# A change to a kernel

A Trainium2 kernel in raw Bass. Each change is traced through the code before it is run; then its result is given, and at the end why.

## The inputs

From the reference program:

~~~python
D_MODEL = 1024
BATCH = 1
SEQ = 256
DEPTH = 2
BLOCK = 128
EPS = 1e-6
ROPE_BASE = 10000.0
MLA_HEADS = 8
MLA_NOPE = 64
MLA_ROPE = 32
MLA_V = 64
MLA_Q_RANK = 384
MLA_KV_RANK = 256
SB_HEADS = 8
SB_DIM = 64
RET_HEADS = 8
RET_DK = 64
RET_DV = 64
BRANCH_WIDTH = 512
N_BRANCH = 3
D_FF = 4 * D_MODEL
IN_SIZES = (MLA_Q_RANK, MLA_KV_RANK, MLA_ROPE,
            SB_HEADS * SB_DIM, SB_HEADS * SB_DIM, SB_HEADS * SB_DIM,
            RET_HEADS * RET_DK, RET_HEADS * RET_DK, RET_HEADS * RET_DV, RET_HEADS * RET_DV,
            N_BRANCH * D_MODEL)
D_IN = sum(IN_SIZES)
HEAD_DIM = 64
GROUP_W = D_MODEL // 4
MIX_W = 4 * GROUP_W
DIFF_HEADS = GROUP_W // HEAD_DIM
DIFF_QK_DIM = HEAD_DIM // 2
CONV_W = GROUP_W
CONV_KERNEL = 31
GMLP_HEADS = GROUP_W // HEAD_DIM
GMLP_W = GROUP_W
CHUNK = 128
FOX_HEADS = GROUP_W // HEAD_DIM
FOX_W = GROUP_W
D_FF_2 = ((8 * D_MODEL // 3 + 127) // 128) * 128
Q_BLOCK = 128
N_MOD = 9
NEG_INF = -1e30
DIFF_Q0 = 0
GMLP0 = CONV0 + 2 * CONV_W
def setup_inputs(seed=0):
    out = dict(first_inputs(seed))
    for name, value in second_inputs(seed + 1).items():
        if name != "x":
            out[name + "_2"] = value
    return out
def setup_inputs(seed=0):
    import zlib
    import numpy as np
    out = dict(_drawn_inputs(seed))
    spreads = {}
    factors = {'mla_q_norm_g': 8.0,
     'mla_kv_norm_g': 8.0,
     'ret_norm_g': 7.299,
     'final_norm_g': 2.767,
     'diff_qk_g_2': 8.0,
     'diff_lambda_2': 8.0,
     'diff_out_g_2': 7.388,
     'conv_b_2': 8.0,
     'conv_norm_g_2': 7.107,
     'conv_norm_b_2': 35.542,
     'gmlp_norm_g_2': 8.0,
     'gmlp_norm_b_2': 40.193,
     'gmlp_bs_2': 3.734,
     'fox_qk_g_2': 8.0,
     'fox_fb_2': 33.44}
    for name, (base, spread) in spreads.items():
        noise = np.random.default_rng([zlib.crc32(name.encode()), seed]).standard_normal(out[name].shape)
        drawn = base * np.exp(spread * noise) if base else spread * noise
        out[name] = __import__('jax').numpy.asarray(drawn.astype(out[name].dtype))
    for name, factor in factors.items():
        out[name] = (out[name] * factor).astype(out[name].dtype)
    return out
~~~

## The kernel

This version passes the check below. Parts that the changes do not touch are left out, as marked.

~~~python
import math
import numpy as np
import concourse.bass as bass
from concourse import mybir
F32 = mybir.dt.float32
F32R = mybir.dt.float32r
I32 = mybir.dt.int32
ACT = mybir.ActivationFunctionType
ALU = mybir.AluOpType
AX = mybir.AxisListType
P = 128
T = 256
# ... lines 13 to 25 left out
ADA_W = 9 * D // ADA_Q
# ... lines 27 to 49 left out
GROUPS1 = (
    [("n1", "A"), ("cq01", "A"), ("cq2kv0", "A"), ("kv1pe", "A"), ("rq0", "A"), ("rq1", "A"), ("rk0", "A"), ("rk1", "A"),
     ("nc", "A")] + [(f"rsw{g}", "V") for g in range(4)] + [("psw", "V")]
    + [(n, "A") for n in ("bq0", "bq1", "bk0", "bk1")]
    + [(f"uq{g}", "A") for g in range(4)] + [(f"kn{g}", "V") for g in range(4)] + [("kv0", "V"), ("kv1", "V")]
    + [(f"qsw{g}", "V") for g in range(4)]
    + [(n, "A") for n in ("bv0", "bv1", "rv0", "rv1")] + [("rg0", "V"), ("rg1", "V")]
    + [(f"g{j}", "V") for j in range(12)]
    + [("ym0", "V"), ("ym1", "V")] + [(f"b1_{j}", "V") for j in range(4)]
    + [("yv0", "A"), ("yv1", "A")] + [(f"b0_{j}", "V") for j in range(4)] + [(f"b2_{j}", "V") for j in range(4)]
    + [(f"wo{j}", "X") for j in range(4)] + [("n2", "A")]
)
for _j in range(FF_TILES):
    GROUPS1 = GROUPS1 + [(f"up{_j}", "A")]
    if _j % 4 == 0 and _j > 0:
        GROUPS1 = GROUPS1 + [(f"ada{_j // 4 - 1}", "V")]
GROUPS1 = GROUPS1 + [("ada3", "V")]
def ffn_groups(n):
    return [(f"{s}{n}_{j}", "V") for j in range(FF2_TILES) for s in ("fg", "fu")]
GROUPS2 = (
# ... lines 70 to 77 stand in the diff
LAST_USE = {"uq0": "uq1", "uq1": "uq3", "ukv": "kv1"}
LAST_USE.update({f"br{n}{h}": f"b{n}_{2 * h + 1}" for n in range(3) for h in range(2)})
class Plan:
    def __init__(self, chunks, groups, x_before=0):
        self.chunks = chunks
        self.index = {n: i for i, (n, _) in enumerate(chunks)}
# ... lines 84 to 88 left out
        for i, name in enumerate(self.split):
# ... lines 90 to 92 left out
            for p, k in chunks:
                if k == "p" and self.index[before] < self.index[p] <= self.index[name] - RAW:
# ... lines 95 to 105 left out
CONST = {}
# ... lines 107 to 114 left out
VEC2 = {}
_at = 0
for _n, _w in (("norm", 24), ("ada_b", MOD), ("dqk", 2), ("dout", 1), ("conv_w", 62), ("conv_b", 2), ("cng", 2), ("cnb", 2), ("fqk", 2)):
    VEC2[_n] = (_at, _w)
    _at += _w
NV2 = _at
ROW2 = {"gng": (0, 256), "gnb": (256, 256), "bs": (512, 512), "fb": (1024, 8), "lam": (1032, 128), "wsT": (1160, 512)}
NR2 = 1672
SIGNALS = (
    "angle_ready", "trig_ready", "cond_exp",
    "a_copied", "a_mla", "a_ret", "a_sb", "act_step", "comb_ready", "conv_done", "conv_exp", "conv_normed",
# ... lines 126 to 132 stand in the diff
    "y_copied", "y_ready", "yrstd_ready", "ysq_ready", "z_ready", "z_rstd", "z_sq",
)
class Machine:
    def __init__(self, nc):
        self.nc = nc
        def sb(name, cols, dt=F32):
            return nc.alloc_sbuf_tensor(name, [P, cols], dt)
# ... lines 140 to 148 left out
        self.work = sb("work", 18432)
# ... lines 150 to 154 left out
        self.v2 = sb("v2", NV2)
# ... lines 156 to 160 left out
        self.ps = [nc.alloc_psum_tensor(f"bank{b}", [P, 512], F32) for b in range(8)]
# ... lines 162 to 172 left out
        self.freed = {"A": self.sem("act_freed"), "V": self.sem("vec_freed"), "X": self.sem("x_ready")}
# ... lines 174 to 189 left out
    def bank(self, plan, name):
        return self.ps[plan.group[name] % 4]
    def const(self, name):
        at, w = CONST[name]
# ... lines 194 to 196 left out
        before = LAYERS * PLAN1.uses[s] if plan is PLAN2 else 0
# ... lines 198 to 204 left out
    def wait_full(self, eng, plan, name):
        g = plan.group[name]
        eng.wait_ge(self.bank_full[g % 4], g // 4 + 1)
    def wait_freed(self, eng, plan, name):
        e, n = plan.freed[name]
        eng.wait_ge(self.freed[e], n)
    def wait_consumed(self, eng, plan, name):
        if name in plan.group:
            self.wait_full(eng, plan, name)
        else:
            downs = [n for n in plan.split if n not in plan.group]
            eng.wait_ge(self["down_used"], downs.index(name) + 1)
def split_high(act, m, plan, l, i):
    name = plan.split[i]
    raw, (high, _) = m.raw_slot(plan, name), m.halves(plan, name)
# ... lines 220 to 222 left out
    act.activation(high[:, 0:SPLIT], raw[:, 0:SPLIT], ACT.Copy).then_inc(m["high_a"], 1)
    act.activation(high[:, SPLIT:CH], raw[:, SPLIT:CH], ACT.Copy).then_inc(m["high_b"], 1)
def split_low_pool(pool, m, plan, l, i):
# ... lines 226 to 228 left out
    pool.tensor_tensor(low[:, 0:SPLIT], raw[:, 0:SPLIT], high[:, 0:SPLIT].bitcast(F32),
                       ALU.subtract).then_inc(m.raw_done[plan.index[name] % RAW], 1)
def split_low_vector(dve, m, plan, l, i):
# ... lines 232 to 234 left out
    dve.tensor_tensor(low[:, SPLIT:CH], raw[:, SPLIT:CH], high[:, SPLIT:CH].bitcast(F32),
                      ALU.subtract).then_inc(m.raw_done[plan.index[name] % RAW], 1)
# ... lines 237 to 239 left out
class Steps:
    def __init__(self, eng, sem):
        self.eng, self.sem, self.n = eng, sem, 0
    def __call__(self, ins):
        self.n += 1
        ins.then_inc(self.sem, 1)
        self.eng.wait_ge(self.sem, self.n)
# ... lines 247 to 252 left out
def softplus(act, m, step, to, z):
    step(act.activation(to, z, ACT.Abs))
    step(act.activation(to, to, ACT.Exp, scale=-1.0))
    act.activation(to, to, ACT.Ln, bias=1.0).then_inc(m["softplus_done"], 1)
def log_sigmoid(dve, m, to, z, n):
    dve.wait_ge(m["softplus_done"], n)
    return dve.scalar_tensor_tensor(to, z, 0.0, to, ALU.min, ALU.subtract)
def norm_square(act, m, k, j):
# ... lines 261 to 263 left out
    act.activation(sq_tiles(m)[:, c], m.x[:, c], ACT.Square).then_inc(m["sq_ready"], 1)
# ... lines 265 to 267 left out
def norm_scale(act, m, plan, k, name):
    m.wait_full(act, plan, name)
    act.activation(rms(m), m.bank(plan, name)[:, 0:T], ACT.Ln, bias=m.small[:, 0:1], scale=1.0 / D).then_inc(m.freed["A"], 1)
    m.wait_freed(act, plan, name)
    act.activation(rms(m), rms(m), ACT.Exp, scale=-0.5).then_inc(m["rstd_ready"], 1)
def norm_high(act, m, k, shift):
    for j in range(4):
        act.wait_ge(m["ht_ready"], 8 * k + 2 * j + 2)
        for t in (2 * j, 2 * j + 1):
            c = slice(t * T, (t + 1) * T)
            if shift is None:
                act.activation(m.hH[:, c], h_temp(m)[:, c], ACT.Copy).then_inc(m["hH_ready"], 1)
# ... lines 280 to 319 left out
def pe_tile(pe, m, plan, l, name, ft, h_wait=None):
# ... lines 321 to 333 left out
def pe_pair(pe, m, plan, l, name, h_wait=None):
# ... lines 335 to 359 left out
def hidden_high(act, m, j, count):
# ... lines 361 to 363 left out
    act.activation(m.uH[:, c], hidden(m, j), ACT.Copy).then_inc(m["uH_ready"], 1)
# ... lines 365 to 373 left out
def pool_layer_end(pool, m, n):
# ... lines 375 to 377 left out
    first = m.layer_sems[0].num
    pool.sem_clear(range(first, first + len(m.layer_sems)))
# ... lines 380 to 382 left out
def tiles(ap, n):
    return ap.rearrange("p (n c) -> p n c", n=n)
# ... lines 385 to 414 left out
ADA_SLOTS = 4
def ada_slot(m, i):
    at = (2 * ADA_W, 3 * ADA_W, 11264, 11264 + ADA_W)[i % ADA_SLOTS]
# ... lines 418 to 430 left out
def score_bank(m, i):
    return m.ps[4 + i % 2][:, 0:384]
# ... lines 433 to 495 left out
    plan = PLAN1
    def full(name):
        return m.bank_full[plan.group[name] % 4]
# ... lines 499 to 633 left out
def mix_high(act, m, source, pair):
    c = slice(2 * pair * T, (2 * pair + 2) * T)
    act.activation(m.hH[:, c], source(m, 2 * pair, 2), ACT.Copy).then_inc(m["mix_high"], 1)
# ... lines 637 to 648 left out
def act_layer1(act, m, l, ada):
    plan = PLAN1
    A = m.freed["A"]
    step = Steps(act, m["act_step"])
    def full(name):
        m.wait_full(act, plan, name)
        if name in plan.split_index:
            at_event(split_high, act, m, plan, l, name)
# ... lines 657 to 664 left out
    for name, t, n in (("cq01", 0, 2), ("cq2kv0", 2, 2), ("kv1pe", 4, 1)):
        full(name)
        act.activation(latent_sq(m, t, n), m.bank(plan, name)[:, 0:n * T], ACT.Square).then_inc(m["csq_ready"], 1)
        act.activation(latent(m, t, 2), m.bank(plan, name)[:, :], ACT.Copy).then_inc(A, 1)
    for g, name in enumerate(("rq0", "rq1", "rk0", "rk1")):
        full(name)
        act.activation(ret_qk(m, 2 * g, 2), m.bank(plan, name)[:, :], ACT.Copy).then_inc(A, 1)
# ... lines 672 to 674 left out
    act.activation(m.rs[:, T:2 * T], b[:, T:2 * T], ACT.Ln, bias=m.small[:, 0:1], scale=1.0 / 256).then_inc(A, 1)
    m.wait_freed(act, plan, "nc")
    act.activation(m.rs[:, :], m.rs[:, :], ACT.Exp, scale=-0.5).then_inc(m["latent_rstd"], 1)
    for g, name in enumerate(("bq0", "bq1", "bk0", "bk1")):
        full(name)
        act.activation(sb_qk(m, 2 * g, 2), m.bank(plan, name)[:, :], ACT.Copy).then_inc(A, 1)
    for g in range(4):
        name, chunk = f"uq{g}", plan.index[f"uq{g // 2}"]
        full(name)
        for i in range(2):
            ins = act.activation(mla_q(m, 2 * g + i)[0:96], m.bank(plan, name)[0:96, i * T:(i + 1) * T], ACT.Copy)
            if i == 1:
                ins.then_inc(A, 1)
            elif g % 2 == 1:
                ins.then_inc(m.raw_done[chunk % RAW], 2)
# ... lines 690 to 692 left out
    for name, v, g in (("bv0", sb_v, 0), ("bv1", sb_v, 1), ("rv0", ret_v, 0), ("rv1", ret_v, 1)):
        full(name)
        act.activation(tiles(v(m), 2)[:, :, g * T:(g + 1) * T], tiles(m.bank(plan, name)[:, :], 2), ACT.Copy).then_inc(A, 1)
# ... lines 696 to 698 left out
    for g in range(2):
        act.wait_ge(m["rg_log"], g + 1)
        act.activation(gates(m, 2 * g, 2), gates(m, 2 * g, 2), ACT.Exp).then_inc(m["rg_exp"], 1)
    for s in range(TASKS + 2):
        if SB <= s < MLA:
# ... lines 704 to 706 left out
            act.activation(z_buf(m, s), score_bank(m, s), ACT.Copy, scale=SB_SCALE).then_inc(m["sb_z"], 1)
# ... lines 708 to 717 left out
        elif MLA < s <= TASKS:
            act.wait_ge(m["turned"], s - MLA)
            act.wait_ge(m["pv_done"], s - 2)
            act.activation(a_buf(m, s - 1), m.ps[6][:, 0:384], ACT.Copy).then_inc(m["a_mla"], 1)
# ... lines 722 to 728 left out
        if s >= 3 and s % 2 == 1:
# ... lines 730 to 732 left out
            act.activation(branch_in(m, tile), m.ps[7][:, (pair % 2) * T:(pair % 2 + 1) * T], ACT.Copy).then_inc(m["y_copied"], 1)
# ... lines 734 to 739 left out
        if s >= 3 and s % 2 == 1:
            m.wait_freed(act, plan, f"g{s // 2 - 1}")
            act.activation(gates(m, s - 3, 2), gates(m, s - 3, 2), ACT.Exp).then_inc(m["gate_ready"], 1)
    for g in range(2):
        m.wait_freed(act, plan, f"ym{g}")
        act.activation(m.scratch[:, g * 512:g * 512 + 512], branch_in(m, 8 + 2 * g, 2), ACT.Square).then_inc(m["ysq_ready"], 1)
    for g in range(2):
        full(f"yv{g}")
        r = m.scratch[:, 1024 + g * 512:1536 + g * 512]
        act.activation(r, m.bank(plan, f"yv{g}")[:, :], ACT.Ln, bias=m.small[:, 0:1]).then_inc(A, 1)
# ... lines 750 to 768 left out
    for j in range(FF_TILES):
# ... lines 770 to 772 left out
        act.activation(relu_temp(m, j), m.bank(plan, f"up{j}")[:, :], ACT.Relu).then_inc(A, 1)
# ... lines 774 to 781 left out
def vec_layer1(dve, m, l):
    plan = PLAN1
    V = m.freed["V"]
    step = Steps(dve, m["vec_step"])
    step(dve.tensor_copy(m.v1[:, :], m.vec1[:, bass.ds(l * NV1, NV1)]))
    def g1(name, t=0):
        at = VEC1[name][0] + t
# ... lines 789 to 792 left out
    def full(name):
        m.wait_full(dve, plan, name)
        if name in plan.split_index:
            at_event(split_low_vector, dve, m, plan, l, name)
# ... lines 797 to 804 left out
    for g in range(4):
        full(f"rsw{g}")
        t1 = rope_temp(m, g)
        dve.tensor_tensor(tiles(t1, 2), tiles(m.bank(plan, f"rsw{g}")[:, :], 2), wide(sin_r, 2), ALU.mult).then_inc(V, 1)
        m.wait_freed(dve, plan, f"rsw{g}")
        dve.wait_ge(m["cos_done"], g + 1)
        dve.tensor_tensor(ret_qk(m, 2 * g, 2), ret_qk(m, 2 * g, 2), t1, ALU.add).then_inc(m["rope_ready"], 1)
    full("psw")
    t1 = rope_temp(m, 4)
    dve.tensor_tensor(t1[:, 0:T], m.bank(plan, "psw")[:, 0:T], sin_m, ALU.mult).then_inc(V, 1)
    m.wait_freed(dve, plan, "psw")
    dve.wait_ge(m["cos_done"], 5)
    dve.tensor_tensor(tiles(mla_k(m, 0, HEADS)[64:96], HEADS), wide(latent(m, 5)[64:96], HEADS), wide(t1[64:96, 0:T], HEADS),
                      ALU.add).then_inc(m["key_rope_ready"], 1)
# ... lines 819 to 822 left out
    for g in range(4):
        full(f"kn{g}")
        dve.tensor_copy(mla_k(m, 2 * g, 2)[0:64], m.bank(plan, f"kn{g}")[0:64, :]).then_inc(V, 1)
    for tt in range(2):
        full(f"kv{tt}")
        for i in range(2):
            ins = dve.tensor_copy(mla_v(m)[:, tt * 512 + i * T:tt * 512 + (i + 1) * T],
                                  m.bank(plan, f"kv{tt}")[:, i * T:(i + 1) * T])
            if i == 1:
                ins.then_inc(V, 1)
            elif tt == 1:
                ins.then_inc(m.raw_done[plan.index["ukv"] % RAW], 2)
        at_event(split_low_vector, dve, m, plan, l, f"kv{tt}")
    for g in range(4):
        full(f"qsw{g}")
        t1 = rope_temp(m, g + 1)
        dve.tensor_tensor(tiles(t1, 2)[0:96], tiles(m.bank(plan, f"qsw{g}")[:, :], 2)[0:96], wide(sin_m[0:96], 2),
                          ALU.mult).then_inc(V, 1)
        m.wait_freed(dve, plan, f"qsw{g}")
        dve.wait_ge(m["cos_done"], 6 + g)
        dve.tensor_tensor(mla_q(m, 2 * g, 2)[0:96], mla_q(m, 2 * g, 2)[0:96], t1[0:96], ALU.add).then_inc(m["mla_rope_ready"], 1)
    for name in ("bv0", "bv1", "rv0", "rv1"):
        full(name)
    for g in range(2):
        full(f"rg{g}")
        log_sigmoid(dve, m, gates(m, 2 * g, 2), m.bank(plan, f"rg{g}")[:, :], g + 1).then_inc(m["rg_log"], 1)
    for g in range(2):
        dve.wait_ge(m["rg_exp"], g + 1)
        dve.tensor_tensor(ret_gate(m, 2 * g, 2), m.bank(plan, f"rg{g}")[:, :], gates(m, 2 * g, 2), ALU.mult).then_inc(V, 1)
    def log_weights(i):
        dve.wait_ge(m["sb_summed"], i - SB + 1)
        step(dve.tensor_tensor(z_buf(m, i), z_buf(m, i), m.ps[6][:, 0:384], ALU.add))
        dve.scalar_tensor_tensor(z_buf(m, i), z_buf(m, i), 0.0, m.const("neg_tr"), ALU.min, ALU.add).then_inc(m["sb_w"], 1)
    for s in range(TASKS + 2):
        if s < SB:
# ... lines 858 to 862 left out
            dve.tensor_tensor(a_buf(m, s)[:, 256:384], score_bank(m, s)[:, 256:384], d[:, 0:128], ALU.mult).then_inc(m["a_ret"], 1)
# ... lines 864 to 874 left out
        elif s < TASKS:
# ... lines 876 to 886 left out
            dve.tensor_tensor(z_buf(m, s), score_bank(m, s), m.const("neg_nat"), ALU.add).then_inc(m["mla_masked"], 1)
# ... lines 888 to 898 left out
        if s >= 2 and s % 2 == 0:
            full(f"g{s // 2 - 1}")
            log_sigmoid(dve, m, gates(m, s - 2, 2), m.bank(plan, f"g{s // 2 - 1}")[:, :], s // 2 + 2).then_inc(V, 1)
    for g in range(2):
        full(f"ym{g}")
        c = branch_in(m, 8 + 2 * g, 2)
        dve.tensor_tensor(c, c, m.bank(plan, f"ym{g}")[:, :], ALU.subtract).then_inc(V, 1)
    def branch(n, j):
        name, chunk = f"b{n}_{j}", plan.index[f"br{n}{j // 2}"]
        m.wait_full(dve, plan, name)
        for i in range(2):
            t = 2 * j + i
            to = comb(m, t) if n == 1 else m.scratch[:, 2048 + (j % 2) * 512 + i * T:2048 + (j % 2) * 512 + (i + 1) * T]
            ins = dve.tensor_tensor(to, m.bank(plan, name)[:, i * T:(i + 1) * T], gates(m, n * 8 + t), ALU.mult)
            if i == 1:
                ins.then_inc(V, 1)
                m.wait_freed(dve, plan, name)
            elif j % 2 == 1:
                ins.then_inc(m.raw_done[chunk % RAW], 2)
        if n != 1:
            add = dve.tensor_tensor(comb(m, 2 * j, 2), comb(m, 2 * j, 2), m.scratch[:, 2048 + (j % 2) * 512:2560 + (j % 2) * 512], ALU.add)
            if n == 2:
                add.then_inc(m["comb_ready"], 1)
            else:
                step(add)
    dve.wait_ge(m["gate_ready"], 12)
# ... lines 925 to 942 left out
    for j in range(4):
# ... lines 944 to 946 left out
        dve.tensor_tensor(m.x[:, c], m.x[:, c], m.bank(plan, name)[:, :], ALU.add).then_inc(m.x_ready, 1)
# ... lines 948 to 951 left out
    def macs(j):
        for i in (2 * j, 2 * j + 1):
# ... lines 954 to 960 left out
            else:
                dve.wait_ge(m["mac_done"], i)
                dve.scalar_tensor_tensor(ada_acc(m, q), ada_slot(m, i), ck, ada_acc(m, q), ALU.mult, ALU.add).then_inc(m["mac_done"], 1)
    def mods(q):
# ... lines 965 to 968 left out
        dve.tensor_tensor(m.mod[:, q * w:(q + 1) * w], m.bank(plan, name)[:, 0:w], b, ALU.add).then_inc(V, 1)
# ... lines 970 to 986 left out
    for b in range(4):
        c = slice(b * 512, b * 512 + 512)
        dve.tensor_tensor(m.x[:, c], m.x[:, c], m.ps[4 + b][:, :], ALU.add).then_inc(m.x_ready, 1)
# ... lines 990 to 992 left out
def pool_layer1(pool, m, l):
    plan = PLAN1
# ... lines 995 to 997 left out
    for name in plan.groups:
# ... lines 999 to 1008 left out
        elif name.startswith("qsw"):
            g = int(name[3:])
            m.wait_full(pool, plan, name)
            c = tiles(mla_q(m, 2 * g, 2), 2)[0:96]
# ... lines 1013 to 1015 left out
def rows(m, name, at=0, n=None):
    a, w = ROW2[name]
    return m.work[:, a + at:a + at + (n or w)]
def diff_qk(m, t, n=1):
    return m.work[:, 1672 + t * T:1672 + (t + n) * T]
def diff_v(m):
# ... lines 1022 to 1027 stand in the diff
    return m.work[:, 3780 + t * T:3780 + (t + n) * T]
def gmlp_u(m, t=0, n=2):
    return m.work[:, 4292 + t * T:4292 + (t + n) * T]
def gmlp_v(m):
    return m.work[:, 4804:5316]
def fox_qk(m, t, n=1):
# ... lines 1034 to 1040 left out
def fox_mask(m, h):
    return m.work[:, 10240 + h * 384:10624 + h * 384]
def fox_spread(m, h, tt):
    return m.work[:, 11776 + (2 * h + tt) * P:11904 + (2 * h + tt) * P]
def head_sq(m, k):
    return m.work[:, (12800, 13312, 17408, 17920)[k]:(13312, 13824, 17920, 18432)[k]]
def head_rs(m, k):
    return m.work[:, (13824, 14336, 15360, 15872)[k]:(14336, 14848, 15872, 16384)[k]]
def temp(m):
    return m.work[:, 14848:15360]
def conv_gate(m):
    return m.work[:, 16384:16896]
def gelu_temp(m):
    return m.work[:, 16896:17408]
LAM, FOX_Y, FOX_L, FOX_LF, FOX_CUM, STAT = 41, 42, 50, 58, 66, 96
def cols(m, at, n=1):
    return m.small[:, at:at + n]
SIGMOIDS2 = 4
# ... lines 1059 to 1065 stand in the diff
def finished(i):
    if 0 <= i < FOX:
        return i // 2 if i % 2 else None
    return i - 4 if i < TASKS2 and i >= FOX else None
def task_of(f):
    return 2 * f + 1 if f < 4 else f + 4
def pe_layer2(pe, m, l):
    plan = PLAN2
    def done(name, mm):
        mm.then_inc(m.bank_full[plan.group[name] % 4], 1)
    def ffn(n, before, norm):
        for j in range(FF2_TILES):
            pe_pair(pe, m, plan, l, f"fg{n}_{j}", norm if j == 0 else None)
            pe_pair(pe, m, plan, l, f"fu{n}_{j}")
            if j > 0:
                pe_down(pe, m, plan, l, f"fd{n}_{j - 1}", j - 1, FF2_TILES, before + j)
        pe_down(pe, m, plan, l, f"fd{n}_{FF2_TILES - 1}", FF2_TILES - 1, FF2_TILES, before + FF2_TILES)
# ... lines 1083 to 1086 left out
    def fill(name):
# ... lines 1088 to 1090 left out
        elif name in plan.split_index and name != "ff":
# ... lines 1092 to 1119 left out
        elif name in ("gs0", "gs1"):
# ... lines 1121 to 1130 left out
        elif name == "cm":
            pe_begin(pe, m, plan, name)
            pe.wait_ge(m["conv_done"], 2)
# ... lines 1134 to 1136 left out
        elif name == "cv":
            pe_begin(pe, m, plan, name)
            pe.wait_ge(m["conv_sq"], 1)
# ... lines 1140 to 1167 left out
    def values(f):
# ... lines 1169 to 1172 left out
        if f == 4:
            m.wait_freed(pe, plan, "fv")
# ... lines 1175 to 1209 left out
def act_layer2(act, m, l, row2):
    plan = PLAN2
    A = m.freed["A"]
    step = Steps(act, m["act_step"])
    act.dma_start(m.work[:, 0:NR2], row2[bass.ds(l, 1)].rearrange("a p f -> (a p) f")).then_inc(m.rows_full, 16)
    def full(name):
        m.wait_full(act, plan, name)
        at_event(split_high, act, m, plan, l, name)
# ... lines 1218 to 1240 left out
    def ffn(n, before):
        for j in range(FF2_TILES):
            name = f"fg{n}_{j}"
            full(name)
            if j >= 2:
                m.wait_freed(act, plan, f"fu{n}_{j - 2}")
            e = gate_temp(m, j)
            softplus(act, m, step, e, m.bank(plan, name)[:, :])
            act.wait_ge(m["fgate_log"], before + j + 1)
            act.activation(e, e, ACT.Exp).then_inc(m["fgate_exp"], 1)
            full(f"fu{n}_{j}")
            m.wait_freed(act, plan, f"fu{n}_{j}")
# ... lines 1253 to 1255 left out
    def head_scale(name, k):
        full(name)
        act.activation(head_rs(m, k), m.bank(plan, name)[:, :], ACT.Ln, bias=m.small[:, 0:1]).then_inc(A, 1)
        m.wait_freed(act, plan, name)
        act.activation(head_rs(m, k), head_rs(m, k), ACT.Exp, scale=-0.5).then_inc(m["z_rstd"], 1)
    def head_values(name, k, to):
        full(name)
        act.activation(head_sq(m, k), m.bank(plan, name)[:, :], ACT.Square).then_inc(m["z_sq"], 1)
        act.activation(to, m.bank(plan, name)[:, :], ACT.Copy).then_inc(A, 1)
    def gelu(name, k, z):
# ... lines 1266 to 1268 left out
        act.activation(gelu_temp(m), z, ACT.Square).then_inc(m["gelu_act"], 1)
# ... lines 1270 to 1273 left out
    def extras(s):
        if s == 1:
            full("ca")
        elif s == 2:
            head_values("fq", 2, fox_qk(m, 0, 2))
        elif s == 3:
            head_values("fk", 3, fox_qk(m, 2, 2))
        elif s == 4:
            at_event(split_high, act, m, plan, l, "ff")
            head_scale("sfq", 2)
            head_scale("sfk", 3)
            m.wait_freed(act, plan, "ff")
            step(act.activation(cols(m, FOX_L, 8), cols(m, FOX_Y, 8), ACT.Abs))
            step(act.activation(cols(m, FOX_L, 8), cols(m, FOX_L, 8), ACT.Exp, scale=-1.0))
            act.activation(cols(m, FOX_L, 8), cols(m, FOX_L, 8), ACT.Ln, bias=1.0).then_inc(m["fox_l"], 1)
        elif s == 5:
            full("gv")
            act.activation(gmlp_v(m), m.bank(plan, "gv")[:, :], ACT.Copy).then_inc(A, 1)
            gelu("gv", 0, gmlp_v(m))
# ... lines 1293 to 1312 stand in the diff
            act.activation(temp(m)[:, 0:T], temp(m)[:, 0:T], ACT.Exp, scale=-0.5).then_inc(m["conv_rstd"], 1)
            act.wait_ge(m["conv_normed"], 2)
            softplus(act, m, step, conv_gate(m), conv_acc(m, 0, 2))
            act.wait_ge(m["conv_log"], 1)
            act.activation(conv_gate(m), conv_gate(m), ACT.Exp).then_inc(m["conv_exp"], 1)
        elif s == 11:
            head_scale("do", 0)
# ... lines 1320 to 1330 left out
    act.activation(diff_v(m), m.bank(plan, "dv")[:, :], ACT.Copy).then_inc(A, 1)
# ... lines 1332 to 1336 left out
    act.activation(conv_gate(m), conv_gate(m), ACT.Exp).then_inc(m["conv_exp"], 1)
    for s in range(TASKS2 + 2):
        f = finished(s - 1)
        if f is not None:
# ... lines 1341 to 1343 left out
            act.activation(a_buf(m, f), m.ps[6][:, 0:384], ACT.Copy).then_inc(m["a_copied"], 1)
# ... lines 1345 to 1354 left out
        if f is not None and f % 2 == 1:
            pair = f // 2
            act.wait_ge(m["pv_done"], f + 1)
            if pair < 2:
                act.activation(head_sq(m, 0)[:, pair * T:(pair + 1) * T], m.ps[7][:, (pair % 2) * T:(pair % 2 + 1) * T],
                               ACT.Square).then_inc(m["o_sq"], 1)
            to = mixed(m, pair if pair < 2 else 4 + pair)
            act.activation(to, m.ps[7][:, (pair % 2) * T:(pair % 2 + 1) * T], ACT.Copy).then_inc(m["y_copied"], 1)
# ... lines 1363 to 1367 left out
def vec_layer2(dve, m, l):
    plan = PLAN2
    V = m.freed["V"]
    step = Steps(dve, m["vec_step"])
    step(dve.tensor_copy(m.v2[:, :], m.vec2[:, bass.ds(l * NV2, NV2)]))
    step(dve.tensor_copy(m.mod[:, :], m.mods[:, bass.ds(l * MOD, MOD)]))
    def v2(name, t=0, n=1):
        at = VEC2[name][0] + t
# ... lines 1376 to 1383 left out
    def full(name):
        m.wait_full(dve, plan, name)
        at_event(split_low_vector, dve, m, plan, l, name)
    def norm(k):
        norm_vector(dve, m, k, lambda t: m.modx[:, 8 * k + t:8 * k + t + 1], lambda t: mod_col(m, 3 * k, t))
    def ffn(n, before):
        for j in range(FF2_TILES):
            e, fg, fu = gate_temp(m, j), f"fg{n}_{j}", f"fu{n}_{j}"
            full(fg)
            log_sigmoid(dve, m, e, m.bank(plan, fg)[:, :], before + j + 1 + (SIGMOIDS2 if before else 0)).then_inc(m["fgate_log"], 1)
            dve.wait_ge(m["fgate_exp"], before + j + 1)
            dve.tensor_tensor(e, m.bank(plan, fg)[:, :], e, ALU.mult).then_inc(V, 1)
# ... lines 1396 to 1399 left out
            dve.tensor_tensor(hidden(m, j), m.bank(plan, fu)[:, :], e, ALU.mult).then_inc(V, 1)
# ... lines 1401 to 1408 left out
        at = 24 if n == 1 else 32
        for t in range(KT):
            c = slice(t * T, (t + 1) * T)
            ins = dve.scalar_tensor_tensor(m.x[:, c], m.ps[4 + t // 2][:, (t % 2) * T:(t % 2 + 1) * T], m.modx[:, at + t:at + t + 1],
                                           m.x[:, c], ALU.mult, ALU.add)
            if t % 2 == 1:
                ins.then_inc(m.x_ready, 1)
    def head_gain(k, qk, gain):
        dve.wait_ge(m["z_rstd"], k + 1)
        dve.scalar_tensor_tensor(qk, qk, gain, head_rs(m, k), ALU.mult, ALU.mult).then_inc(m["z_ready"], 1)
    def gelu(k, z):
        t = gelu_temp(m)
        dve.wait_ge(m["gelu_act"], 2 * k + 1)
        step(dve.tensor_scalar(t, t, 0.044715 * GELU, GELU, ALU.mult, ALU.add))
        dve.tensor_tensor(t, t, z, ALU.mult).then_inc(m["gelu_vec"], 1)
        dve.wait_ge(m["gelu_vec"], 3 * k + 1)
        log_sigmoid(dve, m, temp(m), t, FF2_TILES + 2 + k).then_inc(m["gelu_vec"], 1)
# ... lines 1426 to 1446 stand in the diff
            dve.wait_ge(m["conv_exp"], 1)
            for t in range(2):
                ins = dve.tensor_tensor(conv_in(m, t, PAD), m.bank(plan, "ca")[:, t * T:(t + 1) * T],
                                        conv_gate(m)[:, t * T:(t + 1) * T], ALU.mult)
            ins.then_inc(V, 1)
            m.wait_freed(dve, plan, "ca")
            dve.wait_ge(m["pad_zero"], 1)
        elif s == 2:
            full("fq")
        elif s == 3:
            full("fk")
        elif s == 4:
            full("ff")
            dve.tensor_tensor(cols(m, FOX_Y, 8), m.bank(plan, "ff")[:, 0:8], rows(m, "fb"), ALU.add).then_inc(V, 1)
            m.wait_freed(dve, plan, "ff")
            head_gain(2, fox_qk(m, 0, 2), cols(m, 90))
            head_gain(3, fox_qk(m, 2, 2), v2("fqk", 1))
            dve.wait_ge(m["fox_l"], 1)
            dve.scalar_tensor_tensor(cols(m, FOX_LF, 8), cols(m, FOX_Y, 8), 0.0, cols(m, FOX_L, 8), ALU.min,
                                     ALU.subtract).then_inc(m["fox_lf"], 1)
            dve.wait_ge(m["fox_lf"], 1)
            for h in range(4):
                for tt in range(2):
                    dve.tensor_scalar(fox_spread(m, h, tt), m.const("ones"), cols(m, FOX_LF + 4 * tt + h), None,
                                      ALU.mult).then_inc(m["fox_cum"], 1)
# ... lines 1472 to 1480 stand in the diff
                step(dve.bn_aggr(cols(m, STAT + 6, 2), cols(m, STAT, 6)))
                dve.tensor_copy(cols(m, STAT + 10 + tt), cols(m, STAT + 6))
                ins = dve.tensor_copy(cols(m, STAT + 12 + tt), cols(m, STAT + 7))
                ins.then_inc(m["ln_stat"], 1) if tt == 1 else step(ins)
            dve.wait_ge(m["ln_rstd"], 1)
            v = [gmlp_v(m)[:, tt * T:(tt + 1) * T] for tt in range(2)]
            for tt in range(2):
                ins = dve.tensor_scalar(v[tt], v[tt], cols(m, STAT + 10 + tt), cols(m, STAT + 16 + tt), ALU.subtract, ALU.mult)
# ... lines 1489 to 1515 stand in the diff
                c = conv_acc(m, t)
                step(dve.scalar_tensor_tensor(c, c, v2("cng", t), temp(m)[:, 0:T], ALU.mult, ALU.mult))
                dve.tensor_scalar(c, c, v2("cnb", t), None, ALU.add).then_inc(m["conv_normed"], 1)
            dve.wait_ge(m["conv_normed"], 2)
            g = conv_gate(m)
            log_sigmoid(dve, m, g, conv_acc(m, 0, 2), FF2_TILES + 4).then_inc(m["conv_log"], 1)
            dve.wait_ge(m["conv_exp"], 2)
            dve.tensor_tensor(mixed(m, 2, 2), conv_acc(m, 0, 2), g, ALU.mult).then_inc(m["o_ready"], 2)
        elif s == 11:
# ... lines 1525 to 1527 left out
            dve.scalar_tensor_tensor(o, o, cols(m, 91), head_rs(m, 0), ALU.mult, ALU.mult).then_inc(m["o_ready"], 2)
        if 11 <= s <= 13:
            mix_low(dve, m, mixed, MIX_ORDER[s - 11], s - 11)
    def mask(h):
        m.wait_full(dve, plan, f"cb{h}")
        b, neg, to = m.bank(plan, f"cb{h}"), m.const("neg_nat"), fox_mask(m, h)
        dve.tensor_tensor(to[:, 0:128], neg[:, 0:128], b[:, 0:128], ALU.subtract)
        dve.tensor_tensor(to[:, 128:384], neg[:, 128:384], b[:, 0:256], ALU.subtract).then_inc(V, 1)
        m.wait_freed(dve, plan, f"cb{h}")
# ... lines 1537 to 1545 left out
    dve.tensor_reduce(m.small[:, 92:94], tiles(temp(m)[:, 0:64], 2), AX.X, ALU.add).then_inc(m["lam_sum"], 1)
# ... lines 1547 to 1556 left out
    head_gain(0, diff_qk(m, 0, 2), v2("dqk", 0))
    head_gain(1, diff_qk(m, 2, 2), v2("dqk", 1))
    full("cg")
    log_sigmoid(dve, m, conv_gate(m), m.bank(plan, "cg")[:, :], FF2_TILES + 1).then_inc(V, 1)
    for s in range(TASKS2 + 2):
        k = 8 + 8 * (s % 2)
        z = z_buf(m, s)
        if s < TASKS2:
            dve.wait_ge(m["scored"], s + 1)
            f = finished(s - 2)
            if f is not None:
                dve.wait_ge(m["turned"], f + 1)
            elif s >= 2:
                dve.wait_ge(m["p_ready"], s // 2)
            if s < FOX:
# ... lines 1572 to 1579 stand in the diff
            dve.tensor_reduce(m.small[:, k:k + 1], z[:, 0:128], AX.X, ALU.max, negate=True)
            step(dve.tensor_reduce(m.small[:, k + 1:k + 2], z[:, 128:384], AX.X, ALU.max, negate=True))
# ... lines 1582 to 1588 stand in the diff
            if s < FOX and s % 2 == 1:
                step(dve.tensor_scalar(m.small[:, k + 6:k + 8], m.small[:, k + 6:k + 8], cols(m, LAM), None, ALU.mult))
                z0 = z_buf(m, s - 1)
                step(dve.scalar_tensor_tensor(z[:, 0:128], z[:, 0:128], m.small[:, k + 6:k + 7], z0[:, 0:128], ALU.mult, ALU.add))
                dve.scalar_tensor_tensor(z[:, 128:384], z[:, 128:384], m.small[:, k + 7:k + 8], z0[:, 128:384], ALU.mult,
                                         ALU.add).then_inc(m["p_ready"], 1)
            else:
                step(dve.tensor_scalar(z[:, 0:128], z[:, 0:128], m.small[:, k + 6:k + 7], None, ALU.mult))
                last = dve.tensor_scalar(z[:, 128:384], z[:, 128:384], m.small[:, k + 7:k + 8], None, ALU.mult)
# ... lines 1598 to 1604 stand in the diff
        m.wait_full(dve, plan, name)
        for t in (2 * j, 2 * j + 1):
            c = slice(t * T, (t + 1) * T)
            ins = dve.scalar_tensor_tensor(m.x[:, c], m.bank(plan, name)[:, (t % 2) * T:(t % 2 + 1) * T], mod_col(m, 5, t), m.x[:, c],
                                           ALU.mult, ALU.add)
        ins.then_inc(m.x_ready, 1)
        if j < 3:
            at_event(split_low_vector, dve, m, plan, l, name)
    norm(2)
    at_event(split_low_vector, dve, m, plan, l, "mo3")
    ffn(2, FF2_TILES)
def pool_layer2(pool, m, l):
# ... lines 1617 to 1624 stand in the diff
            if j == FF2_TILES - 1:
                at_event(split_low_pool, pool, m, plan, l, f"fd{name[2]}_{j}")
        elif name == "n2":
            pool.wait_ge(m.rows_full, l * 16 + 16)
            w = tiles(rows(m, "wsT"), 4)
            pool.tensor_tensor(w, w, wide(m.const("tri_le"), 4), ALU.mult).then_inc(m["ws_ready"], 1)
            pool.memset(m.work[:, 3208:3208 + PAD], 0.0)
            pool.memset(m.work[:, 3208 + CW:3208 + CW + PAD], 0.0).then_inc(m["pad_zero"], 1)
# ... lines 1633 to 1638 left out
def vec_setup(dve, m):
    step = Steps(dve, m["vec_step"])
# ... lines 1641 to 1645 left out
    for k in range(2):
        ins = dve.tensor_scalar(tiles(ang[:, 2 * k * T:(2 * k + 2) * T], 2), wide(pos, 2), m.const("freq")[:, k:k + 1], None, ALU.mult)
    step(ins)
    for k in range(2):
        ins = dve.tensor_scalar(tiles(n, 4)[:, k::2], tiles(ang, 4)[:, k::2], 1.0 / (2 * math.pi), 0.25 - 0.25 * k, ALU.mult, ALU.add)
# ... lines 1651 to 1675 left out
def vec_final(dve, m):
    dve.wait_ge(m["rstd_ready"], 1)
    dve.wait_ge(m["sq_ready"], 4)
    for t in range(KT):
        c = slice(t * T, (t + 1) * T)
        at = VEC1["final"][0] + t
        dve.scalar_tensor_tensor(m.x[:, c], m.x[:, c], m.vec1[:, at:at + 1], rms(m), ALU.mult, ALU.mult)
def build(nc, x, pos, c, consts, vec1, vec2, row2, stream1, stream2, ada, out):
    m = Machine(nc)
    with nc.Block() as block:
        @block.sync
        def _(sp):
# ... lines 1688 to 1706 left out
        def _(act):
# ... lines 1708 to 1718 left out
        def _(dve):
# ... lines 1720 to 1730 left out
        def _(pool):
# ... lines 1732 to 1740 left out
        def _(pe):
# ... lines 1742 to 1750 left out
def constants():
    out = np.zeros((P, NC), np.float32)
    def put(name, a):
        at, w = CONST[name]
# ... lines 1755 to 1794 left out
def first_chunk(name, a, l):
    w = a["w_in"][l]
    at = {"rq": 2208, "rk": 2720, "rv": 3232, "rg": 3744, "bq": 672, "bk": 1184, "bv": 1696, "g": 4256}
# ... lines 1798 to 1819 left out
def second_chunk(name, a, l):
    w = a["w_in_2"][l]
    at = {"dq": 0, "dk": 256, "dv": 512, "ca": 768, "cg": 1024, "gu": 1280, "gv": 1536, "fq": 1792, "fk": 2048, "fv": 2304, "ff": 2560}
# ... lines 1823 to 1837 left out
        for i, (name, _) in enumerate(plan.chunks):
# ... lines 1839 to 1841 left out
def laid_out(a):
# ... lines 1843 to 1845 left out
    for l in range(LAYERS):
        for key, name in (("mix", "norm_mix_g"), ("cq", "mla_q_norm_g"), ("ckv", "mla_kv_norm_g"), ("ret", "ret_norm_g"),
                          ("mlp", "norm_mlp_g")):
            at, w = VEC1[key]
            vec1[:, l * NV1 + at:l * NV1 + at + w] = feature(a[name][l])
        at, w = VEC1["final"]
        vec1[:, l * NV1 + at:l * NV1 + at + w] = feature(a["final_norm_g"])
        def put(key, v):
            at, w = VEC2[key]
# ... lines 1855 to 1864 left out
        def row(key, v):
            at, w = ROW2[key]
# ... lines 1867 to 1894 left out
~~~

## The check

Each version is built for the chip and then run in the instruction-level simulator with its race detector on. The run must end, and the outputs must be finite and agree with the reference within bounds. A version can fail by a data race, a semaphore race, a deadlock, NaN or inf, wrong values, a read of memory that it has not written, or a refusal by the build. The simulator fills memory that was never written with NaN and refuses most reads of bytes that still belong to an earlier tile. The race detector takes semaphore waits and drains, with what follows from them, as order. Queue order serves between TensorE's matmuls and transposes, except in the row-tile case below; on another engine it does not order a compute instruction's write after an earlier compute instruction's read, whatever the distance. It also counts as data races, when nothing orders them, two engines on one PSUM bank and 32-partition quadrant, reads included; two matmuls from different row tiles of one tiling mode into one bank and quadrant; and two Pool instructions in which different Q7 cores both read or both write the same 16 partitions, the cores being counted from each operand's start partition. A wait on an engine's compute instruction covers its earlier compute instructions. Most reads of SBUF or PSUM bytes last written under another tensor's name are refused, padding included.

## Change 1, to the kernel above

~~~diff
--- before.py
+++ after.py
@@ -70,8 +70,8 @@
     [("n1", "A")] + ffn_groups(1) + [("n2", "A")]
     + [(n, "A") for n in ("dq", "dk", "dv", "sdq", "sdk")]
     + [("cg", "V"), ("ca", "V"), ("fq", "A"), ("fk", "A"), ("ff", "V"), ("sfq", "A"), ("sfk", "A"), ("gv", "A"),
-       ("cum", "A"), ("cb0", "V"), ("cb1", "V"), ("gu", "A"), ("cb2", "V"), ("cb3", "V"), ("gs0", "V"), ("gs1", "V"),
-       ("fv", "A"), ("cm", "V"), ("cv", "A"), ("do", "A")]
+       ("cum", "A"), ("cb0", "V"), ("cb1", "V"), ("gu", "A"), ("cb2", "V"), ("cm", "V"), ("cb3", "V"), ("gs0", "V"),
+       ("gs1", "V"), ("fv", "A"), ("cv", "A"), ("do", "A")]
     + [(f"mo{j}", "X") for j in range(4)]
     + [("n3", "A")] + ffn_groups(2)
 )
@@ -126,7 +126,7 @@
     "conv_rstd", "conv_sq", "conv_step", "cos_done", "cqn_ready", "csq_ready", "down_used", "fgate_exp",
     "fox_cum", "fox_l", "fox_lf", "gelu_act", "gelu_vec", "gv_ready", "hH_ready", "h_ready", "high_a", "high_b",
     "ht_ready", "key_rope_ready", "lam_exp", "lam_sum", "latent_rstd", "ln_rstd", "ln_stat", "mac_done", "masked", "mix_high", "mix_low",
-    "softplus_done", "rg_log", "gate_ready", "fgate_log", "conv_log",
+    "softplus_done", "rg_log", "gate_ready", "fgate_log", "conv_log", "pool_step",
     "mla_exp", "mla_masked", "mla_p", "mla_rope_ready", "mla_top", "mods_ready", "o_ready", "o_sq", "p_ready",
     "pad_zero", "pv_done", "rg_exp", "rope_ready", "rstd_ready", "sb_l", "sb_ln", "sb_summed", "sb_w", "sb_z",
     "scored", "soft_exp", "sq_ready", "top", "turned", "uH_ready", "uL_ready", "u_ready", "vec_step", "ws_ready",
@@ -1022,6 +1022,7 @@
     return m.work[:, 2696:3208]
 PAD = 30
 CW = T + PAD
+POOL_TAPS = 15
 def conv_in(m, t, tap):
     return m.work[:, 3208 + t * CW + tap:3208 + t * CW + tap + T]
 def conv_acc(m, t, n=1):
@@ -1059,7 +1060,7 @@
 TASKS2 = 12
 FOX = 8
 FILL2 = {0: ("ca",), 1: ("fq",), 2: ("fk",), 3: ("ff", "sfq", "sfk"), 4: ("gv",), 5: ("cum", "cb0", "cb1"),
-         6: ("gu", "cb2"), 7: ("cb3", "gs0", "gs1"), 8: ("fv", "cm"), 9: ("cv",), 10: ("do",)}
+         6: ("gu", "cb2", "cm"), 7: ("cb3",), 8: ("gs0", "gs1", "fv", "cv"), 10: ("do",)}
 MIX_ORDER = (2, 1, 0, 3)
 DIFF_SCALE = 32 ** -0.5
 GELU = 2.0 * math.sqrt(2.0 / math.pi)
@@ -1293,20 +1294,19 @@
         elif s == 6:
             full("cum")
             act.activation(cols(m, FOX_CUM, 8), m.bank(plan, "cum")[:, 0:8], ACT.Copy).then_inc(A, 1)
+        elif s == 7:
+            full("gu")
+            act.activation(gmlp_u(m), m.bank(plan, "gu")[:, :], ACT.Copy).then_inc(A, 1)
+            m.wait_freed(act, plan, "cm")
+            act.activation(head_sq(m, 1), conv_acc(m, 0, 2), ACT.Square).then_inc(m["conv_sq"], 1)
             act.wait_ge(m["ln_stat"], 1)
             step(act.activation(cols(m, STAT + 16, 2), cols(m, STAT + 12, 2), ACT.Ln, bias=m.small[:, 0:1]))
             act.activation(cols(m, STAT + 16, 2), cols(m, STAT + 16, 2), ACT.Exp, scale=-0.5).then_inc(m["ln_rstd"], 1)
-        elif s == 7:
-            full("gu")
-            act.activation(gmlp_u(m), m.bank(plan, "gu")[:, :], ACT.Copy).then_inc(A, 1)
         elif s == 8:
             gelu("gu", 1, gmlp_u(m))
         elif s == 9:
             full("fv")
             act.activation(fox_v(m), m.bank(plan, "fv")[:, :], ACT.Copy).then_inc(A, 1)
-            m.wait_freed(act, plan, "cm")
-            act.activation(head_sq(m, 1), conv_acc(m, 0, 2), ACT.Square).then_inc(m["conv_sq"], 1)
-        elif s == 10:
             full("cv")
             act.activation(temp(m)[:, 0:T], m.bank(plan, "cv")[:, 0:T], ACT.Ln, bias=m.small[:, 0:1], scale=1.0 / 256).then_inc(A, 1)
             m.wait_freed(act, plan, "cv")
@@ -1426,21 +1426,16 @@
         dve.wait_ge(m["gelu_act"], 2 * k + 2)
         dve.tensor_tensor(z, z, t, ALU.mult).then_inc(m["gelu_vec"], 1)
         dve.wait_ge(m["gelu_vec"], 3 * k + 3)
-    conv_tap = [0]
-    def conv(n):
-        for _ in range(n):
-            k = conv_tap[0]
-            if k == 31:
-                return
-            conv_tap[0] += 1
+    def conv(s):
+        for k in range(POOL_TAPS + 4 * (s - 1), min(POOL_TAPS + 4 * s, 31)):
             for t in range(2):
                 w = v2("conv_w", t * 31 + k)
-                if k == 0:
+                if k == POOL_TAPS:
                     ins = dve.tensor_scalar(conv_acc(m, t), conv_in(m, t, k), w, v2("conv_b", t), ALU.mult, ALU.add)
                 else:
-                    dve.wait_ge(m["conv_step"], 2 * k - 1 + t)
+                    dve.wait_ge(m["conv_step"], 2 * (k - POOL_TAPS) - 1 + t)
                     ins = dve.scalar_tensor_tensor(conv_acc(m, t), conv_in(m, t, k), w, conv_acc(m, t), ALU.mult, ALU.add)
-                ins.then_inc(m["conv_done"] if k == 30 else m["conv_step"], 1)
+                ins.then_inc(m["conv_step"], 1)
     def extras(s):
         if s == 1:
             full("ca")
@@ -1472,9 +1467,20 @@
         elif s == 5:
             full("gv")
             gelu(0, gmlp_v(m))
+            dve.wait_ge(m["pool_step"], 2 * POOL_TAPS)
+            dve.wait_ge(m["conv_step"], 2 * (31 - POOL_TAPS))
+            dve.tensor_tensor(conv_acc(m, 0, 2), conv_acc(m, 0, 2), conv_gate(m), ALU.add).then_inc(m["conv_done"], 2)
         elif s == 6:
             mask(0)
             mask(1)
+        elif s == 7:
+            full("gu")
+            mask(2)
+            m.wait_full(dve, plan, "cm")
+            for t in range(2):
+                ins = dve.scalar_tensor_tensor(conv_acc(m, t), m.bank(plan, "cm")[:, 0:T], -1.0 / 256, conv_acc(m, t), ALU.mult, ALU.add)
+            ins.then_inc(V, 1)
+            m.wait_freed(dve, plan, "cm")
             for tt in range(2):
                 v = gmlp_v(m)[:, tt * T:(tt + 1) * T]
                 step(dve.bn_stats(cols(m, STAT, 6), v))
@@ -1489,27 +1495,19 @@
             step(ins)
             step(dve.tensor_tensor(tiles(gmlp_v(m), 2), tiles(gmlp_v(m), 2), wide(rows(m, "gng"), 2), ALU.mult))
             dve.tensor_tensor(tiles(gmlp_v(m), 2), tiles(gmlp_v(m), 2), wide(rows(m, "gnb"), 2), ALU.add).then_inc(m["gv_ready"], 2)
-        elif s == 7:
-            full("gu")
-            mask(2)
         elif s == 8:
             mask(3)
             m.wait_freed(dve, plan, "cum")
             gelu(1, gmlp_u(m))
-        elif s == 9:
-            full("fv")
             for t in range(2):
                 name = f"gs{t}"
                 m.wait_full(dve, plan, name)
                 dve.tensor_tensor(tiles(mixed(m, 4 + t), 2), tiles(m.bank(plan, name)[:, 0:T], 2), wide(rows(m, "bs", t * P, P), 2),
                                   ALU.add).then_inc(V, 1)
-            m.wait_full(dve, plan, "cm")
-            for t in range(2):
-                ins = dve.scalar_tensor_tensor(conv_acc(m, t), m.bank(plan, "cm")[:, 0:T], -1.0 / 256, conv_acc(m, t), ALU.mult, ALU.add)
-            ins.then_inc(V, 1)
-            m.wait_freed(dve, plan, "cm")
+            m.wait_freed(dve, plan, "gs1")
             dve.tensor_tensor(mixed(m, 4, 2), mixed(m, 4, 2), gmlp_u(m), ALU.mult).then_inc(m["o_ready"], 2)
-        elif s == 10:
+        elif s == 9:
+            full("fv")
             dve.wait_ge(m["conv_rstd"], 1)
             dve.wait_ge(m["conv_sq"], 1)
             for t in range(2):
@@ -1572,8 +1570,8 @@
                 dve.tensor_tensor(z, score_bank(m, s), m.const("neg_nat"), ALU.add).then_inc(m["masked"], 1)
             else:
                 h = s - FOX
-                step(dve.scalar_tensor_tensor(z[:, 0:128], score_bank(m, s)[:, 0:128], cols(m, FOX_CUM + h), fox_mask(m, h)[:, 0:128],
-                                              ALU.add, ALU.add))
+                dve.scalar_tensor_tensor(z[:, 0:128], score_bank(m, s)[:, 0:128], cols(m, FOX_CUM + h), fox_mask(m, h)[:, 0:128],
+                                         ALU.add, ALU.add)
                 dve.scalar_tensor_tensor(z[:, 128:384], score_bank(m, s)[:, 128:384], cols(m, FOX_CUM + 4 + h),
                                          fox_mask(m, h)[:, 128:384], ALU.add, ALU.add).then_inc(m["masked"], 1)
             dve.wait_ge(m["masked"], s + 1)
@@ -1582,7 +1580,7 @@
             dve.tensor_scalar(m.small[:, k + 2:k + 4], m.small[:, k:k + 2], DIFF_SCALE if s < FOX else 1.0, None,
                               ALU.mult).then_inc(m["top"], 1)
         if s >= 2:
-            conv(4)
+            conv(s)
         if s < TASKS2:
             dve.wait_ge(m["soft_exp"], 2 * s + 2)
             step(dve.reciprocal(m.small[:, k + 6:k + 8], m.small[:, k + 4:k + 6]))
@@ -1598,7 +1596,7 @@
                 last.then_inc(m["p_ready"], 1) if s >= FOX else step(last)
         extras(s)
         if s == 1:
-            conv(4)
+            conv(1)
     mix_low(dve, m, mixed, MIX_ORDER[3], 3)
     for j in range(4):
         name = f"mo{j}"
@@ -1617,8 +1615,25 @@
     plan = PLAN2
     split_low_pool(pool, m, plan, l, 0)
     split_low_pool(pool, m, plan, l, 1)
+    def taps(first, last):
+        for k in range(first, last):
+            for t in range(2):
+                at = VEC2["conv_w"][0] + t * 31 + k
+                w, acc = m.v2[:, at:at + 1], conv_gate(m)[:, t * T:(t + 1) * T]
+                if k == 0:
+                    ins = pool.tensor_scalar(acc, conv_in(m, t, k), w, None, ALU.mult)
+                else:
+                    pool.wait_ge(m["pool_step"], 2 * k - 1 + t)
+                    ins = pool.scalar_tensor_tensor(acc, conv_in(m, t, k), w, acc, ALU.mult, ALU.add)
+                ins.then_inc(m["pool_step"], 1)
     for name in plan.groups:
         at_event(split_low_pool, pool, m, plan, l, name)
+        if name == "ca":
+            m.wait_freed(pool, plan, "ca")
+            taps(0, 4)
+        elif name in ("fq", "fk", "ff"):
+            at = 4 * ("fq", "fk", "ff").index(name) + 4
+            taps(at, min(at + 4, POOL_TAPS))
         if name.startswith("fu") and not name.endswith("_0"):
             j = int(name[4:])
             at_event(split_low_pool, pool, m, plan, l, f"fd{name[2]}_{j - 1}")
~~~

### Trace

1. The hunks, in order.
 - GROUPS2: "cm" moves to follow "cb2".
 - SIGNALS: gains "pool_step".
 - `POOL_TAPS = 15` is new.
 - FILL2: cm goes to fill 6, cb3 alone to 7, gs0, gs1, fv, cv to 8, nothing at 9.
 - ACT extras: conv square and ln_rstd move to s = 7, the cv work to s = 9.
 - `conv(s)` on Vector now does taps 15 to 30.
 - DVE extras: joining add at s = 5; cm update and layer-norm at s = 7; gs0/gs1 at s = 8; conv norm at s = 9.
 - The FOX mask add loses one `step`.
 - Pool gains `taps`, accumulating into `conv_gate`.

2. Group order and bank rotation. Number cg 0, ca 1, fq 2, fk 3, ff 4, sfq 5, sfk 6, gv 7, cum 8, cb0 9, cb1 10, gu 11, cb2 12, cm 13, cb3 14, gs0 15, gs1 16, fv 17, cv 18, do 19. FILL2 read in order gives 8,9,10 / 11,12,13 / 14 / 15,16,17,18 / 19, the same sequence. Freed counts: V order is cg, ca, ff, cb0, cb1, cb2, cm, cb3, gs0, gs1. Vector increments V at s = 6 (mask 0, 1), s = 7 (mask 2, cm), s = 8 (mask 3, gs0, gs1): equal. A order gv, cum, gu, fv, cv, do is what ACT does at s = 5, 6, 7, 9, 9, 11. Counts agree.

3. Can the earlier cm lock TensorE? cm reuses cb0's bank, freed by Vector's `mask(0)` at s = 6, and waits `conv_done` 2, from Vector at s = 5. Vector's s = 6 needs ACT's soft_exp 14, and ACT's iteration 6 starts by needing the turn of f = 2. In the old order cb2 at fill 6 already waited for cum's bank, freed in ACT extras 6, after that turn; so the turn precedes fill 6 on TensorE. ACT's extras follow its exps, because extras 4 waits for freed "ff", which Vector gives only after soft_exp of s = 4. Likewise the old cm at fill 8 waited for cb3, freed in Vector extras 8, so a fill may wait on the same step's Vector extras. No cycle.

4. Steps 7 to 9 between ACT and Vector. At 7 ACT copies gu, waits freed cm, issues conv_sq, then waits ln_stat. Vector does mask 2, frees cm, then issues ln_stat and waits ln_rstd: consistent order. Fill 8: gs0 needs gu freed (ACT 7), gs1 needs cb2 (Vector 7), fv needs cm (Vector 7), cv needs cb3, from `mask(3)`, the first thing in Vector extras 8, ahead of its waits on gs0 and gs1. At 9 ACT waits full cv, gives conv_rstd, waits conv_normed 2; Vector gives that, then conv_log, and waits conv_exp 2. It closes.

5. Vector taps. `range(POOL_TAPS + 4 * (s - 1), min(POOL_TAPS + 4 * s, 31))`: s = 1 gives 15..18, s = 2 19..22, s = 4 27..30, s = 5 is empty. Tap 15 writes with the bias and no wait. At k = 16, t = 0 the wait is 1, and t = 1 waits 2, each the previous tap of its own half. At k = 30, t = 1 the wait is 30; total increments 32, which equals `2 * (31 - POOL_TAPS)`. The padding at columns 15 to 29 was waited on through pad_zero in extras 1.

6. Pool taps. ca: 0..3; fq: 4..7; fk: 8..11; ff: 12..14. k = 0 makes counts 1 and 2; k = 1 waits 1 and 2; k = 14 waits 27 and 28; total 30 = `2 * POOL_TAPS`. All operands start at partition 0, so each Q7 core keeps its own sixteen partitions. The Trainium skill warns that consecutive Pool instructions are not a barrier between cores; the own-count waits order the accumulator regardless. The skill does not name this two-operator instruction for GpSimd; no rule printed forbids SBUF operands with a [P,1] scalar there, which leaves some build risk.

7. Does Pool read the pad without waiting pad_zero? `m.wait_freed(pool, plan, "ca")` is met by an increment before Vector's pad_zero wait. Reading after its own memset would then rest on the chain: Pool splits a low part of a later chunk after n2, TensorE consumes it for ca, Vector waits full ca, increments V, Pool waits. ca is seven groups after n2 and the half pairs are few, so its split appears to follow the memsets. The split schedule lines are left out; the chain is plausible and nothing printed breaks it.

8. conv_gate as accumulator. Vector's two multiplications read it before the V increment, and a wait covers both. v2 was copied earlier on Vector under `step`, so Pool sees it written. The add in extras 5 waits both totals. ACT rewrites conv_gate at s = 9 only after conv_normed 2, later on Vector than that add. The next layer's v2 copy follows Vector's pool_step wait.

9. Can Pool's wait at ca starve a split? `at_event` for ca runs before that wait, so the chunk due there is already split. Vector's extras 1 needs ca and scored 2, neither depending on a Pool split after ca. Later taps wait only on Pool's own counts. No ring of waits appears.

10. Moved reads. temp is overwritten by ACT's Ln at 9; its last gelu use at 8 is ordered because Vector waits gelu_act 4 in extras 8, and ACT's exps at 9 then wait on Vector's top. FOX_CUM at s = 8 was covered through ln_rstd; that wait is now in extras 7, after ACT's copy at 6, still before s = 8. `mixed` before its product now has `wait_freed` on gs1 in place of the cm wait. head_sq 1 was read for sdk long before. Softplus order cg, gv, gu, conv keeps numbers +1 to +4. o_ready still goes gmlp, conv, diff, matching MIX_ORDER.

11. The removed FOX `step`: the two instructions write disjoint columns 0:128 and 128:384, and `masked` on the second covers the first before the reductions.

12. Forecast: no count, bank or ordering fault was found. The riskiest new access is Pool's accumulation in conv_gate and its pad read; the former is closed by freed "ca" and `pool_step` 30, the latter by the chain of step 7. The residual doubt is that chain and the Pool instruction's acceptance. The change should pass.

Verdict before the run: it passes the check (chance of passing: 79 in 100).

### Result

The version was refused by the build.

~~~text
ValueError: I-6046: Engine Pool is invalid for TensorScalarPtr instruction. Must be DVE. A scalar_tensor_tensor runs only on the Vector engine (DVE), and the compiler refuses the program. Use nc.vector.scalar_tensor_tensor
  line 1745, in build: @block.gpsimd
  line 1753, in _: pool_layer2(pool, m, l)
  line 1633, in pool_layer2: taps(0, 4)
  line 1627, in taps: ins = pool.scalar_tensor_tensor(acc, conv_in(m, t, k), w, acc, ALU.mult, ALU.add)
~~~

## Trying a fix

The message refuses `pool.scalar_tensor_tensor`, reached through `taps(0, 4)`: that instruction runs only on the Vector engine. The k = 0 branch was emitted before it, so `pool.tensor_scalar` with a [P, 1] weight was not what the message names. The faulty line is in the new `taps` and serves every k from 1 to 14; the kernel already uses `pool.tensor_tensor`. A repair that keeps the taps on Pool must split each later tap into a product and an add, order both, and find a product buffer. `fox_mask` of heads 0 and 1 suits it: Vector first writes them in extras 6, after its `pool_step` wait. Each later tap then gives four increments, so the total is 2 + 4 * 14 = 58, which Vector must await. Pool also reads its memset pads, so it should wait for `pad_zero`.

~~~diff
--- before.py
+++ after.py
@@ -1468,5 +1468,5 @@
             full("gv")
             gelu(0, gmlp_v(m))
-            dve.wait_ge(m["pool_step"], 2 * POOL_TAPS)
+            dve.wait_ge(m["pool_step"], 4 * POOL_TAPS - 2)
             dve.wait_ge(m["conv_step"], 2 * (31 - POOL_TAPS))
             dve.tensor_tensor(conv_acc(m, 0, 2), conv_acc(m, 0, 2), conv_gate(m), ALU.add).then_inc(m["conv_done"], 2)
@@ -1618,17 +1618,20 @@
     def taps(first, last):
         for k in range(first, last):
+            if k > 0:
+                pool.wait_ge(m["pool_step"], 4 * k - 2)
             for t in range(2):
                 at = VEC2["conv_w"][0] + t * 31 + k
-                w, acc = m.v2[:, at:at + 1], conv_gate(m)[:, t * T:(t + 1) * T]
-                if k == 0:
-                    ins = pool.tensor_scalar(acc, conv_in(m, t, k), w, None, ALU.mult)
-                else:
-                    pool.wait_ge(m["pool_step"], 2 * k - 1 + t)
-                    ins = pool.scalar_tensor_tensor(acc, conv_in(m, t, k), w, acc, ALU.mult, ALU.add)
-                ins.then_inc(m["pool_step"], 1)
+                to = conv_gate(m)[:, t * T:(t + 1) * T] if k == 0 else fox_mask(m, t)[:, 0:T]
+                pool.tensor_scalar(to, conv_in(m, t, k), m.v2[:, at:at + 1], None, ALU.mult).then_inc(m["pool_step"], 1)
+            if k > 0:
+                pool.wait_ge(m["pool_step"], 4 * k)
+                for t in range(2):
+                    acc = conv_gate(m)[:, t * T:(t + 1) * T]
+                    pool.tensor_tensor(acc, acc, fox_mask(m, t)[:, 0:T], ALU.add).then_inc(m["pool_step"], 1)
     for name in plan.groups:
         at_event(split_low_pool, pool, m, plan, l, name)
         if name == "ca":
             m.wait_freed(pool, plan, "ca")
+            pool.wait_ge(m["pad_zero"], 1)
             taps(0, 4)
         elif name in ("fq", "fk", "ff"):
~~~

Tap k waits for 4k - 2, makes its two products, waits for 4k and makes its two adds, ending at 4k + 2. The last tap reaches 58, which Vector's wait requires, so no product or accumulator value is read early and no buffer is rewritten under a read. The borrowed mask columns are new: a left-out helper may overlap them before s = 6. The unseen split events and the other moved accesses also stay possible faults. Chance of passing: 77 in 100.

The patched version passed the check.

The run confirms that Pool takes the split taps, that their 58 increments meet Vector's wait, and that the borrowed mask columns clash with nothing the check sees; the patched version was not run on a chip. The patch cures the fault and keeps all 15 Pool taps. It gives up the single instruction per tap and half. The added `pad_zero` wait was not tested alone, so its need is unproven.

## Why change 1 failed

The engine alone decides: by the build's message, a `scalar_tensor_tensor` belongs to Vector, whatever its operands, waits or counts. Before the change the printed code kept to that, because Vector made every convolution tap and each printed `scalar_tensor_tensor` was issued by `dve`.

On a chip. The build refuses this version, so no program exists and nothing reaches a chip.

The trace in hindsight. Step 6 went wrong. It reached the deciding instruction, saw that nothing named it for GpSimd, and went on with "no rule printed forbids SBUF operands with a [P,1] scalar there". That took the absence of a rule as leave, for an instruction new to its engine. In the kernel before the change, the printed Pool compute is `tensor_tensor` and `memset`. That was a warning, not proof: the rule comes from the message.

Step 12 kept "the Pool instruction's acceptance" as a residual doubt, yet ranked Pool's accumulation and pad read as riskiest and forecast a pass.

The counts that the trace gives for the change as written, 30 for `pool_step` and 32 for `conv_step`, are right. The first belongs to one increment per tap and half; the patched version needs 58, while the second stays.

To carry over. When a change moves arithmetic to another engine, check each instruction kind against what that engine is shown to issue elsewhere in the kernel; a fused `scalar_tensor_tensor` is refused on Pool whatever its operands and waits. A kind that the engine is not shown to issue is a doubt to settle, not yet a fault: `pool.tensor_scalar` is not in the printed kernel before the change either, and the build took it in the patched version.
